# A change to a kernel

A Trainium2 kernel in raw Bass. Each change is traced through the code before it is run; then its result is given, and at the end why.

## The inputs

From the reference program:

~~~python
D_MODEL = 1024
BATCH = 1
SEQ = 512
DEPTH = 1
CHUNK = 64
EPS = 1e-6
A_HEADS = 8
A_KV_HEADS = 2
A_HEAD_DIM = 64
A_GROUP = A_HEADS // A_KV_HEADS
A_WINDOW = 128
A_WINDOW_CHUNKS = A_WINDOW // CHUNK
REL_BUCKETS = 32
REL_MAX_DIST = 128
B_HEADS = 4
B_KEY_DIM = 128
B_VAL_DIM = 128
B_CONV = 4
B_CONV_CH = 2 * B_HEADS * B_KEY_DIM + B_HEADS * B_VAL_DIM
MEM_LEN = 256
X_HEADS = 4
X_HEAD_DIM = 128
N_GROUPS = 4
EXPERTS_PER_GROUP = 8
N_EXPERTS = N_GROUPS * EXPERTS_PER_GROUP
TOP_K_IN_GROUP = 2
D_EXPERT = 256
IN_SIZES = (A_HEADS * A_HEAD_DIM, A_KV_HEADS * A_HEAD_DIM, A_KV_HEADS * A_HEAD_DIM,
            B_HEADS * B_KEY_DIM, B_HEADS * B_KEY_DIM, B_HEADS * B_VAL_DIM, B_HEADS * B_VAL_DIM,
            B_HEADS, B_HEADS, D_MODEL, D_MODEL)
IN_COLS = sum(IN_SIZES)
kernel_name = "hybrid_swa_gdn_hmoe_block"
~~~

The reference program's inputs, by name, type and shape:

~~~text
x: float32 [1, 512, 1024]
mem: float32 [1, 256, 1024]
rel_bias_table: float32 [32, 8]
norm_mix_g: float32 [1, 1024]
w_in: float32 [1, 1024, 4872]
a_sink: float32 [1, 8]
b_conv_w: float32 [1, 4, 1536]
b_A_log: float32 [1, 4]
b_dt_bias: float32 [1, 4]
b_norm_g: float32 [1, 128]
w_up_a: float32 [1, 512, 1024]
w_up_b: float32 [1, 512, 1024]
w_out: float32 [1, 1024, 1024]
norm_x_g: float32 [1, 1024]
norm_mem_g: float32 [1, 1024]
w_cq: float32 [1, 1024, 512]
w_ck: float32 [1, 1024, 512]
w_cv: float32 [1, 1024, 512]
w_co: float32 [1, 512, 1024]
norm_ffn_g: float32 [1, 1024]
w_group_router: float32 [1, 1024, 4]
b_group_router: float32 [1, 4]
w_expert_router: float32 [1, 1024, 32]
b_expert_router: float32 [1, 32]
w_exp_gate: float32 [1, 32, 1024, 256]
w_exp_up: float32 [1, 32, 1024, 256]
w_exp_down: float32 [1, 32, 256, 1024]
norm_final_g: float32 [1024]
~~~

## The kernel

This version passes the check below. Parts that the changes do not touch are left out, as marked.

~~~python
from contextlib import ExitStack
import numpy as np
# ... lines 3 to 8 stand in the diff
AX = mybir.AxisListType.X
P = 128
T = 512
NT = T // P
D = 1024
KD = D // P
EPS = 1e-6
A_HEADS, A_DIM, WIN = 8, 64, 64
A_KEYS = 3 * WIN
BIAS_W = 192
B_HEADS = 4
X_HEADS = 4
MEM = 256
NM = MEM // P
BUCKETS = 32
EXPERTS, GROUPS, PER_GROUP, FE = 32, 4, 8, 256
CAP = 64
ROUNDS = T // CAP
ROUND_SLOTS = CAP * EXPERTS
SLOTS = T * EXPERTS
PAD_TOKEN = 1 << 20
LEVELS = [1, 2, 4, 8, 16, 32, 64]
BANKS = 8
# ... lines 32 to 38 stand in the diff
BIG = 1e30
C_AQ, C_AK, C_BQ, C_BZ, C_AB, C_GA, C_GB = 0, 512, 768, 2304, 2816, 2824, 3848
K_ID, K_INCL, K_STRICT, K_ONES, K_M1T, K_LEVEL = 0, 1, 2, 3, 4, 5
# ... lines 42 to 73 left out
def job_order():
    jobs = [("vec",)] + [("hT", "mix", t, q) for t in range(NT) for q in range(2)]
    jobs += [("conv", 0)]
    for i in range(1, 12):
        if i == 4:
            jobs.append(("bias",))
        jobs.append(("conv", i))
# ... lines 81 to 87 stand in the diff
            out += [(kind, a), (kind, b)]
        for n in range(1, len(LEVELS)):
            out += [("P", a, n), ("P", b, n)]
# ... lines 91 to 107 left out
    for k, job in enumerate(delta):
        jobs.append(job)
        while n < len(other) and n * len(delta) < (k + 1) * len(other):
            jobs.append(other[n])
            n += 1
# ... lines 113 to 119 stand in the diff
    jobs += [("cq", h) for h in range(X_HEADS)]
    jobs += [job for stage, t in [("xs", 0), ("xs", 1), ("xp", 0), ("xs", 2), ("xv", 0), ("xp", 1), ("xs", 3), ("xv", 1),
                                  ("xp", 2), ("co", 0), ("xv", 2), ("xp", 3), ("co", 1), ("xv", 3), ("co", 2)]
             for job in ([(stage, t)] if stage == "xv" else [(stage, t, 0), (stage, t, 1)])]
    ffn = [[("hT", "ffn", t, q) for q in range(2)] for t in range(NT)]
    jobs += ffn[0] + [("rt", 0), ("co", 3, 0)] + ffn[1] + [("co", 3, 1), ("rt", 1)] + ffn[2] + [("rt", 2)]
# ... lines 126 to 132 stand in the diff
    k = job[0]
    if k == "conv":
        return [("w_in", C_BQ + 256 * (job[1] // 2))]
    if k == "z":
        return [("w_in", C_BZ + 256 * job[1])]
    if k == "aq":
        return [("w_in", C_AQ), ("w_in", C_AQ + 256)]
    if k in ("ak", "av"):
        return [("w_in", C_AK)]
    if k == "ga":
        return [("w_in", C_GA + 256 * (job[1] // 2))]
    if k == "gb":
        return [("w_in", C_GB + 256 * (job[1] // 2))]
    if k in ("ua", "ub"):
        return [(k, 512 * (job[1] // 4))]
    if k == "wo":
        return [("wo", 256 * job[1])]
    if k == "ck":
        return [("ck", 256 * job[1])]
    if k == "cv":
        return [("cv", 0), ("cv", 256)]
    if k == "cq":
        return [("cq", 256 * (job[1] // 2))]
    if k == "co":
        return [("co", 512 * job[2])]
    return []
def program(nc, x, mem, rel_bias_table, norm_mix_g, w_in, a_sink, b_conv_w, b_A_log, b_dt_bias, b_norm_g,
# ... lines 160 to 162 left out
    jobs = job_order()
    at = {job: n for n, job in enumerate(jobs)}
    nth = {}
    for who in ("act", "dve"):
        for n, job in enumerate(j for j in jobs if emptied_by(j) == who):
            nth[job] = n + 1
    softmax_at = {jobs[at[("pt", t, 0)] - SOFTMAX_LEAD]: t for t in range(NT)}
    norm_at = {jobs[at[("ty", c)] - NORM_LEAD]: c for c in (0, 2)}
    chunks, last_use = [], {}
    for job in jobs:
        for c in chunks_of(job):
            if c not in last_use:
# ... lines 175 to 180 stand in the diff
    y_rows = nc.dram_tensor("y_rows", (ROUND_SLOTS, D), F32, kind="Internal").ap()
    y_more = nc.dram_tensor("y_more", (SLOTS - ROUND_SLOTS, D), F32, kind="Internal").ap()
    with ExitStack() as ctx:
        def sb(name, shape, dt=F32):
            return ctx.enter_context(nc.sbuf_tensor(name, shape, dt))
        def sem(name):
            return ctx.enter_context(nc.semaphore(name))
        bank = ctx.enter_context(nc.psum_tensor("bank", [P, BANKS, 512], F32))
        xres = sb("xres", [P, NT, D])
        hT = sb("hT", [P, KD, T])
        mT = hT
        rows = sb("rows", [P, 2, D])
        ring = sb("ring", [P, RING, CHUNK_W])
        cst = sb("cst", [P, K_ALL])
        ids = sb("ids", [P, NT], I32)
# ... lines 196 to 202 stand in the diff
                a = buf[:, top[0]:top[0] + words]
                top[0] += words
                assert top[0] <= limit, top[0]
                return a.rearrange(pattern, **kw) if pattern else a
            return cut
        cut = cutter(arena, arena_words)
# ... lines 209 to 211 left out
        zs = cut(NT * T, "p (i h d) -> p i h d", i=NT, h=B_HEADS)
        aqT = cut(4 * T, "p (i t) -> p i t", i=4)
        yaT = aqT
# ... lines 215 to 221 stand in the diff
        work = {}
        for name in ("e", "x", "a", "at", "xt", "bgk", "kd", "bv", "aqk", "w"):
            work[name] = cut(2 * T, "p (b h l) -> p b h l", b=2, h=B_HEADS)
        work["p"] = work["e"]
        u_sb = cut(T, "p (h l) -> p h l", h=B_HEADS)
# ... lines 227 to 243 stand in the diff
        gated = rt[:, 0:P]
        hid = gated
        gate_th = gated
        hidT = rt[:, P:2 * P]
        ysb = rows[:, :, :].rearrange("p t (b n) -> p (t b) n", n=512)[:, 0:DEEP]
        cut = cutter(tiny, 768)
# ... lines 250 to 256 left out
        squares, var, rstd, newton = cut(20), cut(32), cut(32), cut(32)
# ... lines 258 to 262 left out
        cut = cutter(rt, 1280)
# ... lines 264 to 270 left out
        before = cut(160, "p (t e) -> p t e", t=NT + 1)
# ... lines 272 to 288 left out
        first_in = sem("first_in")
        small_in = sem("small_in")
# ... lines 291 to 296 stand in the diff
        rstd_ready = sem("rstd_ready")
        rows_ready = sem("rows_ready")
# ... lines 299 to 320 left out
        merged_ready = sem("merged_ready")
# ... lines 322 to 325 left out
        pad_out, listed, idx_in = sem("pad_out"), sem("listed"), sem("idx_in")
        xg_clear = sem("xg_clear")
        w_loaded = [sem(f"w_loaded{b}") for b in range(UNROLL)]
        idx_set, gathering, turning, loading = sem("idx_set"), sem("gathering"), sem("turning"), sem("loading")
        gathered = [sem(f"gathered{b}") for b in range(UNROLL)]
# ... lines 331 to 342 left out
        def steps(eng, own):
# ... lines 344 to 350 left out
            def after(ins, s=own):
                ins.then_inc(s, 1)
                eng.wait_ge(s, count(s))
            def tell(s):
                eng.sem_inc(s, 1)
                count(s)
            return after, mark, tell, counted
        def job_done(eng, job):
            eng.wait_ge(done, at[job] + 1)
        def job_empty(eng, job):
# ... lines 361 to 366 stand in the diff
            _, n, tp = job
            return zs[:, 2 * tp:2 * tp + 2, 2 * n:2 * n + 2, :].rearrange("p t h d -> p t (h d)")
        def scores_of(t):
            n = A_KEYS if t else P
# ... lines 371 to 374 left out
        HALF = P // 2
# ... lines 376 to 379 left out
        first = [
# ... lines 381 to 403 left out
        def chunk_source(c, lo):
            kind, c0 = c
# ... lines 406 to 410 left out
        def expert_parts(b):
            w = arena[:, b * EW:(b + 1) * EW] if b < UNROLL - 1 else ring[:, :, :].rearrange("p r w -> p (r w)")
            return [w[:, 0:KD * FE].rearrange("p (k f) -> p k f", k=KD),
                    w[:, KD * FE:2 * KD * FE].rearrange("p (k f) -> p k f", k=KD),
                    w[:, 2 * KD * FE:EW].rearrange("p (k n) -> p k n", k=2)]
        def expert_sources(e):
            pick = bass.ds(e, 1) if not isinstance(e, int) else slice(e, e + 1)
            return [w_exp_gate[0, pick].rearrange("o (p k) f -> (o p) k f", k=KD),
                    w_exp_up[0, pick].rearrange("o (p k) f -> (o p) k f", k=KD),
                    w_exp_down[0, pick].rearrange("o (k p) n -> (o p) k n", p=P)]
        @block.sync
# ... lines 422 to 431 stand in the diff
                if n == RING - 1:
# ... lines 433 to 476 stand in the diff
                parts, sources = expert_parts(b), expert_sources(i * UNROLL + b)
                sp.wait_ge(w_loaded[(b - 2) % UNROLL], i * 48 + (48 if b >= 2 else 0))
                sp.sem_inc(loading, 1)
                sp.wait_ge(gu_done, i * UNROLL + (b + 1 - UNROLL))
                for n in range(2):
                    sp.dma_start(parts[n], sources[n]).then_inc(w_loaded[b], 16)
                sp.wait_ge(down_done, i * UNROLL + (b + 1 - UNROLL))
                sp.dma_start(parts[2], sources[2]).then_inc(w_loaded[b], 16)
# ... lines 485 to 490 left out
            with sp.If(most > CAP):
                sp.wait_ge(down_done, EXPERTS)
                for r, e, n in rounds(sp):
                    sp.wait_ge(more_down, n + 1)
                    sp.dma_start(idx_all[0:CAP, :], slot_token.rearrange("(s e) o -> s (e o)", e=EXPERTS)[bass.ds(r * CAP, CAP), :]).then_inc(more_idx_in, 16)
                    for part, src in zip(expert_parts(UNROLL - 1), expert_sources(e)):
                        sp.dma_start(part, src).then_inc(more_w, 16)
            for t in range(NT):
                sp.wait_ge(fin_ready, t + 1)
                sp.dma_start(out[0, t * P:(t + 1) * P, :], xres[:, t, :]).then_inc(out_done, 16)
            sp.wait_ge(out_done, 16 * NT)
# ... lines 502 to 512 stand in the diff
                    for ch in (norm_at[job], norm_at[job] + 1):
                        o_c = o_sb[:, ch % 2]
# ... lines 515 to 546 left out
            pool.wait_ge(pad_out, 16)
# ... lines 548 to 557 left out
            def gather(i, count):
                for b in range(count):
                    if not isinstance(i, int) or i * UNROLL + b >= DEEP:
                        pool.wait_ge(turned, i * UNROLL + (b + 1 - DEEP))
                    col = idx_all[0:CAP, i * UNROLL + b:i * UNROLL + b + 1] if isinstance(i, int) else idx_all[0:CAP, bass.ds(i * UNROLL + b, 1)]
                    pool.tensor_copy(idx[b][0:CAP, :], col).then_inc(idx_set, 1)
                    pool.wait_ge(idx_set, i * UNROLL + b + 1)
# ... lines 565 to 572 left out
            def pick(table, slots, bound, sems):
                for t in range(NT):
                    for j in range(2):
                        pool.indirect_dma_start(out=arena[:, (2 * t + j) * D:(2 * t + j + 1) * D], out_offset=None, in_=table,
                                                in_offset=bass.IndirectOffsetOnAxis(ap=slots[j][:, t:t + 1], axis=0),
                                                bounds_check=bound, oob_is_err=False).then_inc(sems[2 * t + j], 16)
# ... lines 579 to 596 left out
        def _(pe):
            def chunk_here(c):
                pe.wait_ge(chunk_in[place[c] % RING], 32 * (place[c] // RING + 1))
            def sums(o, pairs):
# ... lines 601 to 613 stand in the diff
                    return pe.transpose(o[:, 0:n], vec_rows[0:n, :], ident[0:n, 0:n])
                if k == "bias":
                    return sums(o[0:A_HEADS, 0:BIAS_W], [(table[0:BUCKETS, :], cst[0:BUCKETS, K_BUCKET:K_BUCKET + BIAS_W])])
                if k == "hT":
                    _, phase, t, q = job
                    if phase == "ffn":
                        pe.wait_ge(hrow_ready, t + 1)
                    else:
                        pe.wait_ge(rows_ready, NORM_TILES[phase] + t + 1)
# ... lines 623 to 636 stand in the diff
                        pe.wait_ge(small_in, SMALL)
                    pe.wait_ge(sq_ready, i + 1)
                    for t in range(NT):
                        ins = sums(o[:, t:t + 1], [(conv_sq[:, i % 2, t * P:(t + 1) * P], const(K_ONES)[:, 0:1])])
                    return ins
                if k == "ab":
                    for t in range(NT):
                        ins = sums(o[:, 8 * t:8 * t + 8], [(hT[:, kk, t * P:(t + 1) * P], w_ab[:, kk, :]) for kk in range(KD)])
                    return ins
# ... lines 646 to 652 stand in the diff
                    sums(o[:, 0:16], [(const(K_INCL), g_tok)])
                    return sums(o[:, 16:32], [(const(K_ONES), g_tok)])
                if k == "aq":
                    j = job[1]
                    for kk in range(KD):
                        for v, c in enumerate(chunks_of(job)):
                            ins = pe.matmul(o[HALF * v:HALF * v + HALF, :], wide(c)[:, kk, 64 * j:64 * j + 64], hT[:, kk, :],
                                            start=(kk == 0), stop=(kk == KD - 1))
# ... lines 661 to 667 stand in the diff
                    if t == 0 and g == 0:
                        for need in (("aq", 3), ("ak",)):
                            job_empty(pe, need)
                    v, n = g // 2, A_KEYS if t else P
                    first = t * P - WIN if t else 0
# ... lines 673 to 688 left out
                if k == "pv":
# ... lines 690 to 692 left out
                    for v in range(2):
                        pairs = [(av[:, t, HALF * v:HALF * v + HALF], pt_own[:, 4 * v:4 * v + 4, :])]
# ... lines 695 to 698 left out
                if k in ("G", "kk", "qk", "tA", "tk", "tAT", "tv", "w", "u", "o1", "o2", "S", "ty", "P", "XP", "PX"):
# ... lines 700 to 708 left out
                    for s, v in waits.get(k, []):
# ... lines 710 to 724 left out
                    for h in range(B_HEADS):
                        pairs = {
# ... lines 727 to 738 left out
                        turn = {"tA": lambda: w["x"][:, h], "tAT": lambda: w["a"][:, h], "tk": lambda: qkv[:, 4 + h, tok],
                                "tv": lambda: qkv[:, 8 + h, tok], "ty": lambda: zs[:, c, h]}
                        if k in turn:
                            ins = pe.transpose(oh4[:, h], turn[k](), ident)
                        else:
# ... lines 744 to 761 stand in the diff
                    for i in range(2):
                        ins = sums(o[:, MEM * i:MEM * i + MEM], [(wide(chunks_of(job)[0])[:, kk, P * i:P * i + P], memT[:, kk, :]) for kk in range(KD)])
                    return ins
                if k == "cv":
                    m = job[1]
                    for i, c in enumerate(chunks_of(job)):
                        ins = sums(o[:, 256 * i:256 * i + 256], [(memT[:, kk, m * P:(m + 1) * P], wide(c)[:, kk, :]) for kk in range(KD)])
# ... lines 769 to 776 stand in the diff
                    for i in range(2):
                        h = 2 * hp + i
                        ins = sums(o[:, MEM * i:MEM * i + MEM], [(cqT[:, h, t * P:(t + 1) * P], ckT[:, h, :])])
                    return ins
                if k == "xp":
                    _, t, hp = job
# ... lines 783 to 787 left out
                if k == "xv":
                    t = job[1]
                    job_empty(pe, ("xp", t, 1))
                    for h in range(X_HEADS):
                        ins = sums(oh4[:, h], [(cv[:, m, h * P:(h + 1) * P], probT[t % 2][:, h, m, :]) for m in range(NM)])
                    return ins
# ... lines 794 to 800 stand in the diff
                    return sums(o[:, 0:36], [(hT[:, kk, t * P:(t + 1) * P], w_rt[:, kk, :]) for kk in range(KD)])
                if k == "pos":
# ... lines 803 to 815 left out
            def turn(b, s):
                pe.sem_inc(turning, 1)
                for kk in range(KD):
                    src = xg[:, b % DEEP, :].rearrange("p (d k) -> p k d", k=KD)[:, kk, :]
# ... lines 820 to 840 left out
            def expert(i, b, turn_next):
                e1 = i * UNROLL + b + 1
                pe.wait_ge(w_loaded[b], 48 * i + 48)
# ... lines 844 to 873 left out
        def _(act):
            after, _, _, _ = steps(act, step["act"])
            def copy(o, i, s, scale=1.0):
# ... lines 877 to 899 stand in the diff
                e = emptied["act"]
                if k == "o2":
# ... lines 902 to 907 left out
                if k == "bias":
                    act.wait_ge(biasf_ready, 1)
                    act.dma_start(bias_rows, bias_f[0:A_HEADS, :].rearrange("p (o c) -> p o c", o=1).to_broadcast([A_HEADS, WIN, BIAS_W])).then_inc(bias_out, 16)
                    act.wait_ge(bias_out, 16)
                    act.wait_ge(bias_clear, 1)
                    for lo in (0, WIN):
                        src = bass.AP(tensor=bias_rows.tensor, offset=bias_rows.offset + WIN - 1,
                                      ap=[[BIAS_W - 1, WIN], [WIN * BIAS_W, A_HEADS], [1, 2 * WIN]])
                        act.dma_start(bias[lo:lo + WIN, :, lo:lo + 2 * WIN], src).then_inc(bias_in, 16)
# ... lines 917 to 970 left out
                if k == "tAT":
                    copy(work["at"][:, c % 2], oh4, e)
                if k == "w":
                    copy(work["w"][:, c % 2], oh4, e, scale=-1.0)
                if k == "u":
# ... lines 976 to 989 stand in the diff
                    norm_rows("x", NT, lambda t: xres[:, t, :])
                if k == "cq":
                    copy(cqT[:, c, :], o, e)
                if k == "xs":
                    _, t, hp = job
# ... lines 995 to 1002 stand in the diff
                                                   scale=float(P) ** -0.5, accum_out=stat[:, 8 + h:9 + h])
                        after(ins, e if i else step["act"])
                if k == "xp":
                    if job[1] >= 2 and c == 0:
# ... lines 1007 to 1019 stand in the diff
                if k == "rt" and c == NT - 1:
                    act.wait_ge(grp_ready, 1)
# ... lines 1022 to 1027 left out
            def act_experts(i, count):
                for b in range(count):
# ... lines 1030 to 1033 left out
                    act.wait_ge(y_out[y], i * (32 * UNROLL // DEEP) + 32 * (b // DEEP) + 32)
                    nc.scalar.activation(ysb[:, y, :], bank[:, 4 + b % 2, :], ACT.Copy).then_inc(y_sb, 1)
                    act.wait_ge(y_sb, e1 + 2)
                    for half in range(2):
                        dst = y_rows.rearrange("(s e) n -> s e n", e=EXPERTS)[0:CAP, bass.ds(i * UNROLL + b, 1), 512 * half:512 * half + 512]
                        act.dma_start(dst.rearrange("s o n -> s (o n)"), ysb[CAP * half:CAP * half + CAP, y, :]).then_inc(y_out[y], 16)
# ... lines 1040 to 1045 left out
            with act.If(most > CAP):
# ... lines 1047 to 1050 left out
                for r, e, n in rounds(act):
# ... lines 1052 to 1057 left out
                    for half in range(2):
                        dst = y_more.rearrange("(s e) n -> s e n", e=EXPERTS)[bass.ds(r * CAP - CAP, CAP), bass.ds(e, 1), 512 * half:512 * half + 512]
                        act.dma_start(dst.rearrange("s o n -> s (o n)"), ysb[CAP * half:CAP * half + CAP, 0, :]).then_inc(more_out, 16)
# ... lines 1061 to 1066 left out
        def _(dve):
# ... lines 1068 to 1078 left out
            def rms(base, n, s=None):
                dve.wait_ge(squared, base + n)
# ... lines 1081 to 1084 left out
            def tap(i, s):
                n = 3 * KD + 12 * (3 - s) + i
                return cols[:, n:n + 1]
# ... lines 1088 to 1093 stand in the diff
                mine = emptied_by(job) == "dve"
                if job in norm_at:
                    ch = norm_at[job]
                    job_empty(dve, ("o2", ch + 1))
# ... lines 1098 to 1112 left out
                if k == "bias":
                    after(nc.vector.tensor_copy(bias_f[0:A_HEADS, :], o[0:A_HEADS, 0:BIAS_W]), biasf_ready)
                    tell(e)
                if k == "hT" and mine:
# ... lines 1117 to 1122 stand in the diff
                    for s in range(1, 4):
                        ins = stt(out=y[:, s:T], in0=o[:, 0:T - s], scalar=tap(c, s), in1=y[:, s:T], op0=ALU.mult, op1=ALU.add)
                        if s < 3:
# ... lines 1126 to 1194 left out
                if k in ("kk", "qk"):
                    b, dst, dec = c % 2, *(("x", "a") if k == "kk" else ("aqk", "e"))
                    dve.wait_ge(dec_ready, 2 * c + (1 if k == "kk" else 2))
# ... lines 1198 to 1238 left out
                if k in ("ua", "ub"):
                    job_empty(dve, ("g" + k[1], c))
                    g = (gate_a if k == "ua" else gate_b)[:, c, :]
                    if k == "ua" and c == 0:
                        job_done(dve, ("gb", 7))
                    if k == "ua":
                        after(stt(out=mT[:, c, :], in0=g, scalar=1.0, in1=o, op0=ALU.add, op1=ALU.mult), e)
                    else:
# ... lines 1247 to 1252 stand in the diff
                    after(stt(out=xs, in0=o.rearrange("p (t c) -> p t c", t=2), scalar=0.5, in1=xs, op0=ALU.mult, op1=ALU.add), e)
                    if (q, tp) == (3, 1):
# ... lines 1255 to 1260 stand in the diff
                    _, t, hp = job
                    job_done(dve, job)
                    nm = stat[:, 4 + 2 * hp:6 + 2 * hp]
# ... lines 1264 to 1270 left out
                if k == "co":
                    _, t, n = job
                    xs = xres[:, t, 512 * n:512 * n + 512]
# ... lines 1274 to 1281 left out
                            job_done(dve, ("hT", "ffn", tile - 2, 1))
# ... lines 1283 to 1331 left out
            def dve_experts(i, count):
                for b in range(count):
                    e1 = i * UNROLL + b + 1
                    dve.wait_ge(turned, e1)
                    nc.vector.tensor_copy(xgT[:, b % 2, :, :], bank[:, 0, :].rearrange("p (k s) -> p k s", k=KD)).then_inc(turned_sb, 1)
# ... lines 1337 to 1347 left out
            with dve.If(most > CAP):
                for r, e, n in rounds(dve):
                    dve.wait_ge(more_turned, n + 1)
                    nc.vector.tensor_copy(xgT[:, 0, :, :], bank[:, 0, :].rearrange("p (k s) -> p k s", k=KD)).then_inc(more_turned_sb, 1)
# ... lines 1352 to 1391 left out
~~~

## The check

Each version is built for the chip and then run in the instruction-level simulator with its race detector on. The run must end, and the outputs must be finite and agree with the reference within bounds. A version can fail by a data race, a semaphore race, a deadlock, NaN or inf, wrong values, a read of memory that it has not written, or a refusal by the build. The simulator fills memory that was never written with NaN and refuses most reads of bytes that still belong to an earlier tile.

## Change 1, to the kernel above

~~~diff
--- before.py
+++ after.py
@@ -3,6 +3,7 @@
 import concourse.bass as bass
 from concourse import mybir
 F32 = mybir.dt.float32
+F32R = mybir.dt.float32r
 I32 = mybir.dt.int32
 ALU = mybir.AluOpType
 ACT = mybir.ActivationFunctionType
@@ -32,7 +33,6 @@
 RING = 3
 CHUNK_W = 2048
 UNROLL = 6
-EARLY = 4
 EW = 2 * KD * FE + 2 * D
 TURNS, REST = divmod(EXPERTS, UNROLL)
 DEEP = 3
@@ -81,7 +81,7 @@
         if i >= 3 and i - 3 < 8:
             jobs.append(("ss", i - 3))
     jobs += [("ab",), ("z", 0, 0), ("gcum",), ("z", 0, 1), ("z", 1, 0), ("z", 1, 1)]
-    jobs += [("aq", j) for j in range(4)] + [("ak",), ("av",)]
+    jobs += [("ak",), ("av",)] + [("aq", j) for j in range(4)]
     def chunk_pair(a, b):
         out = []
         for kind in ("G", "kk", "qk", "tA", "tk", "tAT", "tv"):
@@ -113,7 +113,7 @@
     jobs += [("gb", f) for f in range(3)] + [("ty", 2), ("ty", 3)] + [("gb", f) for f in range(3, 8)]
     jobs += [("hT", "mem", t, q) for t in range(NM) for q in range(2)]
     jobs += [("ck", 0), ("ck", 1)]
-    jobs += [(k, f) for f in range(8) for k in ("ua", "ub")]
+    jobs += [(k, f) for k in ("ua", "ub") for f in range(8)]
     jobs += [("wo", q, tp) for q in range(4) for tp in range(2)]
     jobs += [("cv", 0), ("cv", 1)]
     jobs += [("hT", "x", t, q) for t in range(NT) for q in range(2)]
@@ -126,7 +126,8 @@
     jobs += ffn[3] + [("rt", 3), ("pos",)]
     return jobs
 SOFTMAX_LEAD, NORM_LEAD = 3, 3
-ON_ACT = {"o2", "tAT", "w", "u", "ty", "ga", "gb", "pt", "pv", "aq", "ak", "av", "ck", "cv", "cq", "xs", "xp", "xv"}
+ON_ACT = {"o2", "tAT", "w", "u", "ty", "ga", "gb", "pt", "pv", "aq", "ak", "av", "ck", "cq", "xs", "xp"}
+SPLIT = {"conv", "z", "ak", "av", "ua", "ub", "wo", "cq", "co"}
 def emptied_by(job):
     return "act" if job[0] in ON_ACT or job[:2] == ("hT", "ffn") else "dve"
 def chunks_of(job):
@@ -175,6 +176,16 @@
                 chunks.append(c)
             last_use[c] = job
     place = {c: n for n, c in enumerate(chunks)}
+    first_use = {}
+    for job in jobs:
+        for c in chunks_of(job):
+            first_use.setdefault(c, job)
+    split_chunks = [c for c in chunks if first_use[c][0] in SPLIT]
+    part_of = {c: m for m, c in enumerate(split_chunks)}
+    split_at = {}
+    said = {("ua", 0): ("gb", 5), ("ua", 512): ("gb", 7), ("co", 512): ("xs", 0, 0)}
+    for m, c in enumerate(split_chunks[1:], 1):
+        split_at[said.get(c) or first_use[split_chunks[m - 1]]] = m
     bias_rows = nc.dram_tensor("bias_rows", (A_HEADS, WIN, BIAS_W), F32, kind="Internal").ap()
     h_rows = nc.dram_tensor("h_rows", (T, D), F32, kind="Internal").ap()
     slot_token = nc.dram_tensor("slot_token", (SLOTS, 1), I32, kind="Internal").ap()
@@ -196,7 +207,11 @@
         tiny = sb("tiny", [P, 768])
         rt = sb("rt", [P, 1280])
         arena_words = 32768
-        arena = sb("arena", [P, arena_words])
+        with nc.sbuf_tensor("arena", [P, arena_words], F32) as arena:
+            pass
+        sb("arena_below", [P, arena_words // 2])
+        h_hi, h_lo = sb("h_hi", [P, KD, T], F32R), sb("h_lo", [P, KD, T], F32R)
+        w_part = sb("w_part", [P, 2, 2, CHUNK_W], F32R)
         def cutter(buf, limit, start=0):
             top = [start]
             def cut(words, pattern=None, **kw):
@@ -215,7 +230,7 @@
         ybT = qkv[:, 8:12, :]
         akT = cut(T)
         av = cut(NT * P, "p (i t) -> p i t", i=NT)
-        bias = cut(A_HEADS * A_KEYS, "p (h k) -> p h k", h=A_HEADS)
+        bias = rows[:, :, :].rearrange("p t d -> p (t d)")[:, 0:A_HEADS * A_KEYS].rearrange("p (h k) -> p h k", h=A_HEADS)
         score = cut(A_HEADS * A_KEYS)
         pt_own = cut(A_HEADS * P, "p (h k) -> p h k", h=A_HEADS)
         pt_prev = cut(A_HEADS * P, "p (h k) -> p h k", h=A_HEADS)
@@ -227,17 +242,16 @@
         state = cut(T, "p (h l) -> p h l", h=B_HEADS)
         o_sb = cut(2 * T, "p (b h l) -> p b h l", b=2, h=B_HEADS)
         conv_y, conv_th, conv_sq = gate_a[:, 0:2, :], gate_a[:, 2:4, :], gate_a[:, 4:6, :]
-        cut = cutter(arena, arena_words, EARLY * EW)
-        ckT = cut(X_HEADS * MEM, "p (h m) -> p h m", h=X_HEADS)
-        cv = cut(NM * X_HEADS * P, "p (m c) -> p m c", m=NM)
-        cqT = cut(X_HEADS * T, "p (h t) -> p h t", h=X_HEADS)
-        oxT = cqT
-        prob, probT = cut(X_HEADS * MEM), cut(X_HEADS * MEM)
-        ring_p = ring[:, place[("cq", 256)] % RING, :]
-        prob = [v.rearrange("p (h m) -> p h m", h=X_HEADS) for v in (prob, ring_p[:, 0:X_HEADS * MEM])]
-        probT = [v.rearrange("p (h m t) -> p h m t", h=X_HEADS, m=NM) for v in (probT, ring_p[:, X_HEADS * MEM:])]
-        memT = cut(KD * MEM, "p (k m) -> p k m", k=KD)
-        gain_ffn, gain_out = arena[:, arena_words - 2 * D:arena_words - D], arena[:, arena_words - D:arena_words]
+        memT = arena[:, 10240:12288].rearrange("p (k m) -> p k m", k=KD)
+        cqT = arena[:, 12288:14336].rearrange("p (h t) -> p h t", h=X_HEADS)
+        ckT = arena[:, 14336:15360].rearrange("p (h m) -> p h m", h=X_HEADS)
+        cv = arena[:, 15360:16384].rearrange("p (m c) -> p m c", m=NM)
+        hT_flat = hT[:, :, :].rearrange("p k t -> p (k t)")
+        prob = [hT_flat[:, D * n:D * n + D].rearrange("p (h m) -> p h m", h=X_HEADS) for n in range(2)]
+        probT = [hT_flat[:, D * n:D * n + D].rearrange("p (h m t) -> p h m t", h=X_HEADS, m=NM) for n in (2, 3)]
+        gain_slot = place[("cq", 256)] % RING
+        gain_ffn, junk = ring[:, gain_slot, 0:D], ring[:, gain_slot, D:2 * D]
+        gain_out = arena[:, arena_words - D:arena_words]
         cut = cutter(hT[:, :, :].rearrange("p k t -> p (k t)"), KD * T)
         xg = cut(DEEP * D, "p (b d) -> p b d", b=DEEP)[0:CAP]
         xgT = cut(2 * KD * CAP, "p (b k s) -> p b k s", b=2, k=KD)
@@ -291,6 +305,10 @@
         mem_in = sem("mem_in")
         gains_in = sem("gains_in")
         chunk_in = [sem(f"chunk_in{i}") for i in range(RING)]
+        w_hi, w_lo = sem("w_hi"), sem("w_lo")
+        h_hi_ready = {k: sem("h_hi_" + k) for k in ("mix", "x", "y", "m", "ox")}
+        h_lo_ready = {k: sem("h_lo_" + k) for k in ("mix", "x", "y", "m")}
+        m_lo_pool = sem("m_lo_pool")
         done = sem("done")
         emptied = {"act": sem("emptied_act"), "dve": sem("emptied_dve")}
         squared = sem("squared")
@@ -361,6 +379,14 @@
             eng.wait_ge(emptied[emptied_by(job)], nth[job])
         def chunk(c):
             return ring[:, place[c] % RING, :]
+        def chunk_free(eng, c):
+            if c in part_of:
+                eng.wait_ge(w_lo, part_of[c] + 1)
+            else:
+                job_done(eng, last_use[c])
+        def parts_free(eng, m):
+            if m >= 2:
+                job_done(eng, last_use[split_chunks[m - 2]])
         def bank_of(job):
             return bank[:, at[job] % BANKS, :]
         def zs_of(job):
@@ -422,10 +448,11 @@
         def _(sp):
             for t in range(NT):
                 sp.dma_start(xres[:, t, :], x[0, t * P:(t + 1) * P, :]).then_inc(x_in[t], 16)
-            pieces = [(b, i) for b in range(EARLY) for i in range(3)]
+            def load_part(b, i):
+                sp.dma_start(expert_parts(b)[i], expert_sources(b)[i]).then_inc(w_loaded[b], 16)
             for n, c in enumerate(chunks):
                 if n >= RING:
-                    job_done(sp, last_use[chunks[n - RING]])
+                    chunk_free(sp, chunks[n - RING])
                 for lo in (0, HALF):
                     dst = chunk(c)[lo:lo + HALF, :].rearrange("p (k c) -> p k c", k=4 if c[0] in ("ua", "ub", "co") else 8)
                     sp.dma_start(dst, chunk_source(c, lo)).then_inc(chunk_in[n % RING], 16)
@@ -433,44 +460,34 @@
                     for dst, src in small:
                         sp.dma_start(dst, src).then_inc(small_in, 16)
                 if n == RING:
-                    job_done(sp, ("hT", "mix", NT - 1, 1))
+                    sp.dma_start(slot_token.rearrange("(p n) o -> p (n o)", p=P), pad_list).then_inc(pad_out, 16)
+                if n == place[("w_in", C_GB)] + 1:
+                    job_empty(sp, ("sc", NT - 1, 3))
                     sp.dma_start(rows[:, :, :], mem[0].rearrange("(t p) d -> p t d", p=P)).then_inc(mem_in, 16)
-                    sp.dma_start(slot_token.rearrange("(p n) o -> p (n o)", p=P), pad_list).then_inc(pad_out, 16)
-                if n >= place[("wo", 768)]:
-                    if pieces and pieces[0] == (0, 0):
-                        job_empty(sp, ("ub", 7))
-                        job_done(sp, ("ub", 7))
-                    for b, i in pieces[:3]:
-                        sp.dma_start(expert_parts(b)[i], expert_sources(b)[i]).then_inc(w_loaded[b], 16)
-                    del pieces[:3]
-            assert not pieces
-            job_done(sp, ("cv", 1))
-            job_empty(sp, ("cv", 1))
+                if n == place[("wo", 768)]:
+                    sp.wait_ge(merged_ready, KD)
+                    for i in range(3):
+                        load_part(0, i)
+                if n == place[("co", 0)]:
+                    job_done(sp, ("cv", 1))
+                    for i in range(3):
+                        load_part(1, i)
+            chunk_free(sp, ("cq", 256))
             sp.dma_start(gain_ffn, norm_ffn_g[0:1, :].to_broadcast([P, D])).then_inc(gains_in, 16)
-            last_in = {slot: max((last_use[c] for c in chunks if place[c] % RING == slot), key=at.get) for slot in range(RING)}
-            last_in[place[("cq", 256)] % RING] = ("xv", NT - 1)
-            def load_part(b, i):
-                sp.dma_start(expert_parts(b)[i], expert_sources(b)[i]).then_inc(w_loaded[b], 16)
-            def write_row(t):
+            chunk_free(sp, chunks[-1])
+            for slot in range(RING):
+                if slot != gain_slot:
+                    load_part(UNROLL - 1, slot)
+            for t in range(NT):
                 sp.wait_ge(hrow_ready, t + 1)
                 sp.dma_start(h_rows[t * P:(t + 1) * P, :], rows[:, t % 2, :]).then_inc(hrow_out[t % 2], 16)
-            write_row(0)
-            job_done(sp, ("xv", NT - 1))
-            load_part(EARLY, 0)
-            load_part(EARLY, 2)
-            for slot in range(RING):
-                if last_in[slot][0] != "co":
-                    load_part(EARLY + 1, slot)
-            write_row(1)
-            write_row(2)
+            job_done(sp, ("co", NT - 1, 1))
+            for b in range(2, UNROLL - 1):
+                for i in range(3):
+                    load_part(b, i)
             sp.wait_ge(squared, 10 + NT)
+            load_part(UNROLL - 1, gain_slot)
             sp.dma_start(gain_out, norm_final_g.rearrange("(o d) -> o d", o=1).to_broadcast([P, D])).then_inc(gains_in, 16)
-            write_row(3)
-            job_done(sp, ("co", NT - 1, 1))
-            load_part(EARLY, 1)
-            for slot in range(RING):
-                if last_in[slot][0] == "co":
-                    load_part(EARLY + 1, slot)
             sp.wait_ge(listed, 16 * 2 * NT)
             sp.dma_start(idx_all[0:CAP, :], slot_token.rearrange("(s e) o -> s (e o)", e=EXPERTS)[0:CAP, :]).then_inc(idx_in, 16)
             def load_expert(i, b):
@@ -502,11 +519,24 @@
         @block.gpsimd
         def _(pool):
             after, _, _, _ = steps(pool, step["pool"])
+            def low_part(m):
+                c = split_chunks[m]
+                parts_free(pool, m)
+                pool.wait_ge(chunk_in[place[c] % RING], 32 * (place[c] // RING + 1))
+                pool.wait_ge(w_hi, m + 1)
+                after(pool.tensor_tensor(w_part[:, m % 2, 1, :], chunk(c), w_part[:, m % 2, 0, :].bitcast(F32), ALU.subtract), w_lo)
+            low_part(0)
+            job_done(pool, ("hT", "mix", NT - 1, 1))
             after(pool.memset(bias[:, :, :], -BIG), bias_clear)
             pool.wait_ge(small_in, SMALL)
             after(pool.tensor_scalar(gain_b, gain_b, 0.5, None, ALU.mult))
             for job in jobs:
                 k, c = job[0], job[-1]
+                if job in split_at:
+                    low_part(split_at[job])
+                if k == "ub" and c < 4:
+                    pool.wait_ge(h_hi_ready["m"], c + 1)
+                    after(pool.tensor_tensor(h_lo[:, c, :], mT[:, c, :], h_hi[:, c, :].bitcast(F32), ALU.subtract), m_lo_pool)
                 if job in norm_at:
                     pool.wait_ge(o_ready, norm_at[job] // 2 + 1)
                     pool.wait_ge(zs_ready, 4)
@@ -601,13 +631,29 @@
                 for n, (l, r) in enumerate(pairs):
                     ins = pe.matmul(o, l, r, start=(n == 0), stop=(n == len(pairs) - 1))
                 return ins
+            def split_sums(o, pairs):
+                for n, ((l_hi, l_lo), (r_hi, r_lo)) in enumerate(pairs):
+                    pe.matmul(o, l_hi, r_hi, start=(n == 0), stop=False)
+                    pe.matmul(o, l_hi, r_lo, start=False, stop=False)
+                    ins = pe.matmul(o, l_lo, r_hi, start=False, stop=(n == len(pairs) - 1))
+                return ins
+            def w_parts(c, kk, lo, n, k=KD):
+                start = kk * (CHUNK_W // k) + lo
+                return [w_part[:, part_of[c] % 2, i, start:start + n] for i in range(2)]
+            def h_parts(kk, columns=slice(0, T)):
+                return h_hi[:, kk, columns], h_lo[:, kk, columns]
             def wide(c, k=KD):
                 return chunk(c).rearrange("p (k c) -> p k c", k=k)
             def emit(job):
                 k, o = job[0], bank_of(job)
                 oh4 = o.rearrange("p (h l) -> p h l", h=4)
                 for c in chunks_of(job):
-                    chunk_here(c)
+                    if k in SPLIT:
+                        pe.wait_ge(w_hi, part_of[c] + 1)
+                        pe.wait_ge(w_lo, part_of[c] + 1)
+                    else:
+                        chunk_here(c)
+                c0 = chunks_of(job)[0] if chunks_of(job) else None
                 if k == "vec":
                     pe.wait_ge(first_in, FIRST)
                     n = 3 * KD + 48
@@ -623,14 +669,15 @@
                     for j in range(4):
                         ins = pe.transpose(oh4[:, j], rows[:, t % 2, (4 * q + j) * P:(4 * q + j + 1) * P], ident)
                     return ins
-                if k in ("conv", "ga", "gb", "ak"):
-                    if k == "conv":
-                        c, off = chunks_of(job)[0], P * (job[1] % 2)
-                        if job[1] == 0:
-                            job_empty(pe, ("hT", "mix", NT - 1, 1))
-                    else:
-                        c, off = chunks_of(job)[0], 0 if k == "ak" else P * (job[1] % 2)
-                    return sums(o, [(wide(c)[:, kk, off:off + P], hT[:, kk, :]) for kk in range(KD)])
+                if k in ("conv", "ak"):
+                    if job == ("conv", 0):
+                        pe.wait_ge(h_hi_ready["mix"], 2 * NT)
+                        pe.wait_ge(h_lo_ready["mix"], 2 * NT)
+                    off = P * (job[1] % 2) if k == "conv" else 0
+                    return split_sums(o, [(w_parts(c0, kk, off, P), h_parts(kk)) for kk in range(KD)])
+                if k in ("ga", "gb"):
+                    off = P * (job[1] % 2)
+                    return sums(o, [(wide(c0)[:, kk, off:off + P], hT[:, kk, :]) for kk in range(KD)])
                 if k == "ss":
                     i = job[1]
                     if i == 0:
@@ -646,7 +693,7 @@
                 if k == "z":
                     for i in range(2):
                         t = 2 * job[2] + i
-                        ins = sums(o[:, 256 * i:256 * i + 256], [(hT[:, kk, t * P:(t + 1) * P], wide(chunks_of(job)[0])[:, kk, :]) for kk in range(KD)])
+                        ins = split_sums(o[:, 256 * i:256 * i + 256], [(h_parts(kk, slice(t * P, (t + 1) * P)), w_parts(c0, kk, 0, 256)) for kk in range(KD)])
                     return ins
                 if k == "gcum":
                     pe.wait_ge(g_ready, 1)
@@ -661,7 +708,7 @@
                     return ins
                 if k == "av":
                     for t in range(NT):
-                        ins = sums(oh4[:, t], [(hT[:, kk, t * P:(t + 1) * P], wide(("w_in", C_AK))[:, kk, P:2 * P]) for kk in range(KD)])
+                        ins = split_sums(oh4[:, t], [(h_parts(kk, slice(t * P, (t + 1) * P)), w_parts(c0, kk, P, P)) for kk in range(KD)])
                     return ins
                 if k == "sc":
                     _, t, g = job
@@ -744,18 +791,21 @@
                             ins = sums(oh4[:, h], pairs[k]())
                     return ins
                 if k in ("ua", "ub"):
-                    f, src = job[1], yaT if k == "ua" else ybT
+                    f = job[1]
                     if f == 0:
-                        job_empty(pe, ("pv", NT - 1) if k == "ua" else ("ty", NT - 1))
-                    off = P * (f % 4)
-                    return sums(o, [(wide(chunks_of(job)[0], 4)[:, kk, off:off + P], src[:, kk, :]) for kk in range(4)])
+                        for sems in (h_hi_ready, h_lo_ready):
+                            pe.wait_ge(sems["y"], 1 if k == "ua" else 2)
+                    off, first = P * (f % 4), 0 if k == "ua" else 4
+                    return split_sums(o, [(w_parts(c0, kk, off, P, 4), h_parts(first + kk)) for kk in range(4)])
                 if k == "wo":
                     _, q, tp = job
                     if q == 0 and tp == 0:
-                        pe.wait_ge(merged_ready, KD)
+                        pe.wait_ge(h_hi_ready["m"], KD)
+                        pe.wait_ge(m_lo_pool, 4)
+                        pe.wait_ge(h_lo_ready["m"], 4)
                     for i in range(2):
                         t = 2 * tp + i
-                        ins = sums(o[:, 256 * i:256 * i + 256], [(mT[:, kk, t * P:(t + 1) * P], wide(chunks_of(job)[0])[:, kk, :]) for kk in range(KD)])
+                        ins = split_sums(o[:, 256 * i:256 * i + 256], [(h_parts(kk, slice(t * P, (t + 1) * P)), w_parts(c0, kk, 0, 256)) for kk in range(KD)])
                     return ins
                 if k == "ck":
                     job_empty(pe, ("hT", "mem", NM - 1, 1))
@@ -769,8 +819,9 @@
                     return ins
                 if k == "cq":
                     h = job[1]
-                    job_empty(pe, ("hT", "x", NT - 1, 1))
-                    return sums(o, [(wide(chunks_of(job)[0])[:, kk, P * (h % 2):P * (h % 2) + P], hT[:, kk, :]) for kk in range(KD)])
+                    pe.wait_ge(h_hi_ready["x"], 2 * NT)
+                    pe.wait_ge(h_lo_ready["x"], 2 * NT)
+                    return split_sums(o, [(w_parts(c0, kk, P * (h % 2), P), h_parts(kk)) for kk in range(KD)])
                 if k == "xs":
                     _, t, hp = job
                     job_empty(pe, ("cq", X_HEADS - 1))
@@ -794,7 +845,8 @@
                 if k == "co":
                     _, t, n = job
                     job_empty(pe, ("xv", t))
-                    return sums(o, [(oxT[:, kk, t * P:(t + 1) * P], wide(chunks_of(job)[0], 4)[:, kk, :]) for kk in range(4)])
+                    pe.wait_ge(h_hi_ready["ox"], t + 1)
+                    return split_sums(o, [(h_parts(kk, slice(t * P, (t + 1) * P)), w_parts(c0, kk, 0, 512, 4)) for kk in range(4)])
                 if k == "rt":
                     t = job[1]
                     job_empty(pe, ("hT", "ffn", t, 1))
@@ -877,23 +929,40 @@
                 after(nc.scalar.activation(o, i, ACT.Copy, scale=scale), s)
             for dst, src in first:
                 act.dma_start(dst, src).then_inc(first_in, 16)
+            def high_part(m):
+                c = split_chunks[m]
+                parts_free(act, m)
+                act.wait_ge(chunk_in[place[c] % RING], 32 * (place[c] // RING + 1))
+                copy(w_part[:, m % 2, 0, :], chunk(c), w_hi)
+            def high_of_hT(phase, t):
+                for q in range(2):
+                    job_empty(act, ("hT", phase, t, q))
+                    copy(h_hi[:, 4 * q:4 * q + 4, t * P:(t + 1) * P], hT[:, 4 * q:4 * q + 4, t * P:(t + 1) * P], h_hi_ready[phase])
             def norm_rows(phase, tiles, source):
                 base = NORM_TILES[phase]
                 for t in range(tiles):
-                    junk = rows[:, t % 2, :] if phase != "mem" else score[:, 0:D]
+                    dst = rows[:, t % 2, :] if phase != "mem" else score[:, 0:D]
                     if phase == "mix":
                         act.wait_ge(x_in[t], 16)
-                    after(nc.scalar.activation(junk, source(t), ACT.Square, accum_out=squares[:, base + t:base + t + 1]), squared)
+                    after(nc.scalar.activation(dst, source(t), ACT.Square, accum_out=squares[:, base + t:base + t + 1]), squared)
+                if phase == "mix":
+                    high_part(0)
                 act.wait_ge(rstd_ready, {"mix": 1, "mem": 2, "x": 3}[phase])
                 for t in range(tiles):
                     if t >= 2:
                         job_done(act, ("hT", phase, t - 2, 1))
                     after(nc.scalar.activation(rows[:, t % 2, :], source(t), ACT.Copy, scale=rstd[:, base + t:base + t + 1]), rows_ready)
+                    if phase != "mem" and t:
+                        high_of_hT(phase, t - 1)
+                if phase != "mem":
+                    high_of_hT(phase, tiles - 1)
             norm_rows("mix", NT, lambda t: xres[:, t, :])
             for n, job in enumerate(jobs):
                 k, o = job[0], bank_of(job)
                 oh4 = o.rearrange("p (h l) -> p h l", h=4)
                 c = job[-1]
+                if job in split_at:
+                    high_part(split_at[job])
                 mine = emptied_by(job) == "act"
                 if mine:
                     job_done(act, job)
@@ -976,14 +1045,22 @@
                     copy(u_sb[:, :, :], oh4, e)
                 if k == "ty":
                     copy(ybT[:, :, c * P:(c + 1) * P], oh4, e)
+                if job == ("gb", 5):
+                    job_done(act, job)
+                    for n, (y, need) in enumerate(((yaT, ("pv", NT - 1)), (ybT, ("ty", NT - 1)))):
+                        job_empty(act, need)
+                        copy(h_hi[:, 4 * n:4 * n + 4, :], y, h_hi_ready["y"])
+                if k == "ub":
+                    for kk in [c] if c < 4 else range(4, KD) if c == KD - 1 else []:
+                        job_done(act, job)
+                        act.wait_ge(merged_ready, kk + 1)
+                        copy(h_hi[:, kk, :], mT[:, kk, :], h_hi_ready["m"])
                 if job == ("gb", 0):
                     act.wait_ge(mem_in, 16)
                     job_done(act, ("pt", NT - 1, 3))
                     norm_rows("mem", NM, lambda t: rows[:, t, :])
                 if k == "ck":
                     copy(ckT[:, 2 * c:2 * c + 2, :], o.rearrange("p (h m) -> p h m", h=2), e)
-                if k == "cv":
-                    copy(cv[:, c, :], o, e)
                 if k == "wo" and job[1:] == (3, 1):
                     act.wait_ge(res_ready, 1)
                     job_done(act, ("hT", "mem", NM - 1, 1))
@@ -995,8 +1072,8 @@
                     act.wait_ge(xmax_ready, 3 * t + hp + 1)
                     if t >= 2 and hp == 0:
                         job_done(act, ("xp", t - 2, 1))
-                    if t == 1 and hp == 0:
-                        job_done(act, ("cq", X_HEADS - 1))
+                    if t == 0 and hp == 0:
+                        act.wait_ge(h_lo_ready["x"], 2 * NT)
                     for i in range(2):
                         h = 2 * hp + i
                         ins = nc.scalar.activation(prob[t % 2][:, h, :], o[:, MEM * i:MEM * i + MEM], ACT.Exp, bias=stat[:, 4 + h:5 + h],
@@ -1007,13 +1084,14 @@
                         job_done(act, ("xv", job[1] - 2))
                     copy(probT[job[1] % 2][:, 2 * c:2 * c + 2, :, :].rearrange("p h m t -> p (h m) t"), oh4, e)
                 if k == "xv":
-                    copy(oxT[:, :, c * P:(c + 1) * P], oh4, e)
+                    job_done(act, job)
+                    copy(h_hi[:, 0:4, c * P:(c + 1) * P], oh4, h_hi_ready["ox"])
                 if k == "co" and c == 1:
                     t = job[1]
                     job_empty(act, job)
                     if t == 0:
-                        job_empty(act, ("cv", 1))
-                    after(nc.scalar.activation(gain_out, xres[:, t, :], ACT.Square, accum_out=squares[:, 10 + t:11 + t]), squared)
+                        act.wait_ge(w_lo, part_of[("cq", 256)] + 1)
+                    after(nc.scalar.activation(junk, xres[:, t, :], ACT.Square, accum_out=squares[:, 10 + t:11 + t]), squared)
                 if job[:2] == ("hT", "ffn"):
                     _, _, t, q = job
                     copy(hT[:, 4 * q:4 * q + 4, t * P:(t + 1) * P], oh4, e)
@@ -1088,6 +1166,10 @@
             def silu(i):
                 dve.wait_ge(th_ready, i + 1)
                 after(stt(out=qkv[:, i, :], in0=conv_th[:, i % 2, :], scalar=1.0, in1=conv_y[:, i % 2, :], op0=ALU.add, op1=ALU.mult), silu_ready)
+            def low_of_hT(phase, t, q):
+                dve.wait_ge(h_hi_ready[phase], 2 * t + q + 1)
+                s = (slice(0, P), slice(4 * q, 4 * q + 4), slice(t * P, (t + 1) * P))
+                after(tt(h_lo[s], hT[s], h_hi[s].bitcast(F32), ALU.subtract), h_lo_ready[phase])
             for job in jobs:
                 k, o, c = job[0], bank_of(job), job[-1]
                 oh4 = o.rearrange("p (h l) -> p h l", h=4)
@@ -1117,6 +1199,12 @@
                     _, phase, t, q = job
                     dst = (memT if phase == "mem" else hT)[:, 4 * q:4 * q + 4, t * P:(t + 1) * P]
                     after(tt(dst, oh4, gcol[phase][:, 4 * q:4 * q + 4].rearrange("p (h o) -> p h o", o=1).to_broadcast([P, 4, P]), ALU.mult), e)
+                    if phase != "mem":
+                        if t:
+                            low_of_hT(phase, t - 1, q)
+                        if t == NT - 1 and q == 1:
+                            low_of_hT(phase, t, 0)
+                            low_of_hT(phase, t, 1)
                 if k == "conv":
                     y = conv_y[:, c % 2, :]
                     after(ts(y, o, tap(c, 0), None, ALU.mult))
@@ -1247,6 +1335,9 @@
                         after(stt(out=g, in0=g, scalar=1.0, in1=o, op0=ALU.add, op1=ALU.mult), e)
                         dve.wait_ge(e, nth[("ua", c)])
                         after(tt(mT[:, c, :], mT[:, c, :], g, ALU.add), merged_ready)
+                        for kk in range(4, KD) if c == KD - 1 else []:
+                            dve.wait_ge(h_hi_ready["m"], kk + 1)
+                            after(tt(h_lo[:, kk, :], mT[:, kk, :], h_hi[:, kk, :].bitcast(F32), ALU.subtract), h_lo_ready["m"])
                 if k == "wo":
                     _, q, tp = job
                     xs = xres[:, 2 * tp:2 * tp + 2, 256 * q:256 * q + 256]
@@ -1255,6 +1346,16 @@
                         dve.wait_ge(e, nth[job])
                         tell(res_ready)
                         rms(NORM_TILES["x"], NT, rstd_ready)
+                if job == ("gb", 5):
+                    for n, y in enumerate((yaT, ybT)):
+                        dve.wait_ge(h_hi_ready["y"], n + 1)
+                        after(tt(h_lo[:, 4 * n:4 * n + 4, :], y, h_hi[:, 4 * n:4 * n + 4, :].bitcast(F32), ALU.subtract), h_lo_ready["y"])
+                if k == "xv":
+                    dve.wait_ge(h_hi_ready["ox"], c + 1)
+                    s = (slice(0, P), slice(0, 4), slice(c * P, (c + 1) * P))
+                    after(tt(h_lo[s], oh4, h_hi[s].bitcast(F32), ALU.subtract), e)
+                if k == "cv":
+                    after(nc.vector.tensor_copy(cv[:, c, :], o), e)
                 if k == "gb" and c == 1:
                     rms(NORM_TILES["mem"], NM, rstd_ready)
                 if k == "xs":
~~~

### Trace

1. Hunks in order.
- `F32R`; `EARLY` dropped.
- Job order: `ak`, `av` before `aq`; all `ua` before all `ub`.
- `cv`, `xv` leave `ON_ACT`; `SPLIT` added.
- `split_chunks`, `part_of`, `split_at`, `said`.
- `arena` is opened and closed, then `arena_below`, `h_hi`, `h_lo`, `w_part` are allocated.
- `bias` moves to `rows`; `memT`, `cqT`, `ckT`, `cv`, `prob`, `probT`, `gain_ffn` and `junk` get new homes.
- New semaphores; `chunk_free`, `parts_free`.
- SP: chunk waits, mem load, expert loads, gains.
- Pool: `low_part`, `m_lo_pool`. PE: `split_sums` and waits.
- ACT: high parts. DVE: low parts, `xv` and `cv` evacuation.

2. Space. `arena` is 32768 words. `arena_below` is 16384, `h_hi` and `h_lo` 4096 each, `w_part` 2·2·2048 = 8192: 32768 in all. Allocated in stack order, `h_hi` is at arena word 16384, `h_lo` at 20480, `w_part` at 24576. The total does not grow. The aliases are deliberate, so lifetimes must carry them.

3. First-phase layout. The printed cuts sum to 22528 with the old `bias`; the unseen lines 209 to 211 can hold at most 10240. Full use would put `zs` at 10240, `aqT` 12288, `akT` 14336, `av` 14848, `score` 15360 to 16896, `pt_*` to 18944, `work` to 29184, then `u_sb`, `state`, `o_sb` to 31232. The new literals (`memT` 10240, `cqT` 12288, `ckT` 14336, `cv` 15360) match those starts. Those three lines are not printed.

4. Does attention or delta scratch overwrite parts that PE still reads? `conv`, `z`, `ak`, `av` read `h_hi`, `h_lo`, `w_part`; the swap puts `av` before every attention and delta job. `aq` uses plain `hT` and `wide(c)`. Scratch written after such a job's `done` follows `av` on PE, and matmuls complete in program order by the Trainium skill's TensorE page. Closed for the printed writers; early writes in left-out lines cannot be checked.

5. Split numbering: conv m=0..5, z 6,7, AK 8, ua 9,10, ub 11,12, wo 13..16, cq 17,18, co 19,20. m=2 is prepared at `("conv", 2)` and waits for `("conv", 1)`, the last reader of slot 0. m=8 at `("z",1,0)` waits for `("z",0,1)`. m=12 at `("ub",0)` waits for `("ua",7)`. m=20 at `("xs",0,0)` waits for `("cq",3)`. `parts_free` guards both the ACT and Pool writes. `w_hi` has ACT as its only incrementer and `w_lo` has Pool. Pool waits for `w_hi`, so `chunk_free` on `w_lo` covers both ring readers.

6. Deadlock at `("gb",5)`? ACT blocks there on chunk ua0. The ring order is gb768, ck0, ck256, ua0, so SP needs `("gb",7)` done. PE reaches it with ACT stopped before emptying gb5: the jobs are gb0 gb1 gb2 ty2 ty3 gb3 gb4 gb5 gb6 gb7, and eight back from gb7 is gb1, already emptied. It passes.

7. At `("gb",7)` ACT waits for ua512, three behind which is ck0, so `("ck",0)` must be done. Four `hT mem` jobs stand between. Their rows were made at gb0 and DVE empties them. Eight back from ck0 is gb4, emptied. DVE's wait for `h_hi_ready["y"]` was met at gb5. No cycle.

8. Later chunks: ub0 needs ck256; wo0 needs ua512's `w_lo`; cq0 needs wo768's `w_lo`, met at `("wo",2,0)`; cq256 needs `("cv",1)`; co512 needs cq0's `w_lo`. Each precedes its waiter. `norm_rows("x")` now blocks ACT for all `hT x` empties, while PE must first pass `cv`. With `cv` emptied by DVE, no ACT release is missing there.

9. Do `high_of_hT` and `low_of_hT` cross? ACT at tile t scales t, then copies t−1 after its two `job_empty` waits. DVE empties (t,q) first, then waits for h_hi of (t−1,q), count 2(t−1)+q+1. For t=1, q=0 the count is 1, available once (0,0) is emptied and rows of tile 1 are scaled. Tile 3 is finished after its own emptying. At t=2 ACT waits only for `done` of tile 0. The totals, 2·4=8, match PE's waits.

10. `h_hi` reuse. The y copies at gb5 follow `ty` and `pv`; the delta scratch there is past its last use, because ty depends on the final norm. `ub` c<4 overwrites index c after `job_done(ub c)`: all `ua`, which read 0..3, are done, and `ub` reads 4..7. Indices 4..7 wait for ub 7. Pool supplies four low parts and DVE four; `wo` waits for 8, 4 and 4. The x writes follow `res_ready`, after the last `wo`. The `ox` writes follow `xv`, after `cq`.

11. `xv` bank: ACT reads first; DVE waits for `h_hi_ready["ox"]`, c+1, then reads the same PSUM and signals `e`. The two reads are ordered, so the collision named by the Trainium skill's PSUM page is avoided. Pool's new operands are all SBUF. `split_sums` sets `start` only on the first of 3·n matmuls, and groups in one bank follow one another.

12. `bias` in `rows`: Pool's memset waits for `job_done(("hT","mix",3,1))`, the last reader. The mem load waits for `job_empty(("sc",3,3))`, and `mem_in` is needed only at gb0. SP stops there after issuing gb256's chunk, and `sc` needs no later chunk. Closed.

13. `prob` in `hT`: PE reads only parts for `cq`. ACT waits `h_lo_ready["x"]` at 8 before its first Exp, so DVE's reads of `hT` are over. ffn writes to `hT` follow PE's `xv` 3, which precedes `hT ffn`.

14. Expert loads. b=0 (0..6144) waits `merged_ready` 8, after the gates' last read. b=1 (6144..12288) follows `cv` 1, the last reader of `memT`. b=2..4 (to 30720) follow the last `co`. The ring pieces follow co512's `w_lo`, count 21. The gain slot is reloaded after four `hrow_ready` and `squared` 14, so `gain_ffn` and `junk` are finished. `gain_out` (31744 up) follows the last read of `w_part`.

15. Was the removed `job_done` before `pad_out` needed? The DMA now follows chunk 0's `w_lo`. Where `pad_list` lives is in left-out lines. If it is in DRAM or among constants loaded otherwise, nothing is lost; printed lines show no writer.

16. Who first writes F32R bytes? ACT copies produce hi, and Pool or DVE subtraction produces lo, both with F32R output; `.bitcast(F32)` reads the rounded value. Three products keep all but lo·lo. The skill does not state F32R's rounding, but the compensation lets small errors through only at second order.

17. Weighing. No printed line gives a fault. The riskiest access is the write of `w_part` slot 1 (28672 up) for ua0 over `state` and `o_sb`; `said` puts it at gb5, after `ty` 3. What remains is left-out early writers of aliased scratch, `pad_list`, and the builder's view of a closed handle. The forecast is a pass.

Verdict before the run: it passes the check (chance of passing: 79 in 100).

### Result

The version passed the check.

## Why change 1 passed

A near version failed with a data race:

~~~text
RaceCondition: Single-core race (core 0)
WRITE(arena) without proper synchronization with prior op READ(arena) which is DVE instruction #400, but this WRITE is only synchronized with DVE instructions through #399. The current op is SDMA packets on HWDGE queue of SP (qSPDynamicHW) engines 0,1,2,3,4,5,6,7,8,9,10,11,12,13,14,15 (#77 on engine 0).
Prior Instruction I-6702 : DVE TensorTensor wait:S[emptied_dve]>=162 out=[dt.float32@hT_set+3584:[[4096, 128], [1, 512]]] in=[dt.float32@hT_set+3584:[[4096, 128], [1, 512]], dt.float32@arena_set+3584:[[32768, 128], [1, 512]]] op=AluOpType.add  update:S[merged_ready]++1
[cut]
~~~

From that version to this one:

~~~diff
--- before.py
+++ after.py
@@ -127,5 +127,5 @@
     return jobs
 SOFTMAX_LEAD, NORM_LEAD = 3, 3
-ON_ACT = {"o2", "tAT", "w", "u", "ty", "ga", "gb", "pt", "pv", "aq", "ak", "av", "ck", "cv", "cq", "xs", "xp"}
+ON_ACT = {"o2", "tAT", "w", "u", "ty", "ga", "gb", "pt", "pv", "aq", "ak", "av", "ck", "cq", "xs", "xp"}
 SPLIT = {"conv", "z", "ak", "av", "ua", "ub", "wo", "cq", "co"}
 def emptied_by(job):
@@ -466,5 +466,5 @@
                     sp.dma_start(rows[:, :, :], mem[0].rearrange("(t p) d -> p t d", p=P)).then_inc(mem_in, 16)
                 if n == place[("wo", 768)]:
-                    job_empty(sp, ("ub", 7))
+                    sp.wait_ge(merged_ready, KD)
                     for i in range(3):
                         load_part(0, i)
@@ -1062,6 +1062,4 @@
                 if k == "ck":
                     copy(ckT[:, 2 * c:2 * c + 2, :], o.rearrange("p (h m) -> p h m", h=2), e)
-                if k == "cv":
-                    copy(cv[:, c, :], o, e)
                 if k == "wo" and job[1:] == (3, 1):
                     act.wait_ge(res_ready, 1)
@@ -1357,4 +1355,6 @@
                     s = (slice(0, P), slice(0, 4), slice(c * P, (c + 1) * P))
                     after(tt(h_lo[s], oh4, h_hi[s].bitcast(F32), ALU.subtract), e)
+                if k == "cv":
+                    after(nc.vector.tensor_copy(cv[:, c, :], o), e)
                 if k == "gb" and c == 1:
                     rms(NORM_TILES["mem"], NM, rstd_ready)
~~~

The tightest place is SP's load of expert 0 into `arena` words 0..6143 while DVE finishes the merge. For each `ub` job DVE's merge posts twice: the `stt` that writes `g` signals `e` (`emptied_dve`), then `tt(mT[:, c, :], mT[:, c, :], g, ALU.add)` reads `g` and signals `merged_ready`. `job_empty(sp, ("ub", 7))` therefore proves only the first of the two.

The near version used that wait. Its message names the pair: the SDMA WRITE to `arena` was ordered with DVE only through #399, while I-6702 (#400), the add, still read `arena_set+3584` and wrote `hT_set+3584`. 3584 is 7·512, so this is c = 7. I-6702's update of `merged_ready` identifies it as the merge add.

This version has `sp.wait_ge(merged_ready, KD)` before `load_part(0, i)`. There are eight adds, each raising `merged_ready` by one, so 8 means that the add of c = 7 has completed. The rule, from the code and the message, is that a semaphore orders only the instruction that posts it and what precedes that instruction's completion, not a later reader on the same engine. The early load could hand the add expert weights on a chip; not run.

The trace in hindsight. The forecast was right. Step 14 decided the reported race: "waits `merged_ready` 8, after the gates' last read" is a line that the near version lacked, as it lacked step 8's `cv` emptied by DVE, though step 17 ranked the `w_part` write as riskier. Recounted and correct: 22528, 10240, EW = 6144, 30720, 31744, 21 split chunks.

Step 9 is loose: "At t=2 ACT waits only for `done` of tile 0" holds before the scaling; afterwards `high_of_hT(phase, 1)` also waits for both tile 1 empties. No cycle follows.

Steps 3, 4 and 15 rest on left-out lines (two cuts, early scratch writers, `pad_list`). The pass settles, for the simulator, these, the closed `arena` handle and step 16's rounding doubt.

To carry over. When a change lets a DMA overwrite a buffer after a job's "emptied" signal, check whether the engine reads that buffer again in a later instruction, and wait on the semaphore which that last reader posts.
